# A change to a kernel

A Trainium2 kernel in Tile. Each change is traced through the code before it is run; then its result is given, and at the end why.

## The inputs

From the reference program:

~~~python
D_MODEL = 4096
BATCH = 1
SEQ = 256
DEPTH = 1
CHUNK = 64
N_LEFT_CHUNKS = 8
BAND = N_LEFT_CHUNKS + 1
A_WIDTH = D_MODEL // 2
A_HEAD_DIM = 128
A_HEADS = A_WIDTH // A_HEAD_DIM
REL_MAX = 128
REL_SIZE = REL_MAX + CHUNK
B_WIDTH = D_MODEL - A_WIDTH
POOL_WINDOWS = (2, 4, 8, 16)
B_GROUPS = len(POOL_WINDOWS)
B_GROUP_DIM = B_WIDTH // B_GROUPS
MIX_WIDTH = A_WIDTH + B_WIDTH
IN_COLS = 4 * A_WIDTH + 2 * B_WIDTH
XA_HEADS = 4
XA_HEAD_DIM = D_MODEL // 16
XA_WIDTH = XA_HEADS * XA_HEAD_DIM
N_MEM = 256
EPS = 1e-6
NEG_INF = -1e30
kernel_name = "hybrid_chunked_attn_multiscale_pool_block"
_drawn_inputs = setup_inputs
def setup_inputs(seed: int = 0) -> dict:
    key = jax.random.key(seed)
    ks = jax.random.split(key, 18)
    f32 = jnp.float32
    def nrm(k, shape, scale):
        return jax.random.normal(k, shape, f32) * scale
    def gain(k, shape):
        return 1.0 + 0.05 * jax.random.normal(k, shape, f32)
    return {
        "x": nrm(ks[0], (BATCH, SEQ, D_MODEL), 1.0),
        "mem": nrm(ks[1], (BATCH, N_MEM, D_MODEL), 1.0),
        "g_mix_pre": gain(ks[2], (DEPTH, D_MODEL)),
        "w_in": nrm(ks[3], (DEPTH, D_MODEL, IN_COLS), D_MODEL ** -0.5),
        "rel_bias": nrm(ks[4], (DEPTH, A_HEADS, REL_SIZE), 0.5),
        "w_pool": nrm(ks[5], (DEPTH, B_GROUPS, B_GROUP_DIM, B_GROUP_DIM), B_GROUP_DIM ** -0.5),
        "pool_scale": gain(ks[6], (DEPTH, B_WIDTH)),
        "w_out": nrm(ks[7], (DEPTH, MIX_WIDTH, D_MODEL), MIX_WIDTH ** -0.5),
        "g_mix_post": gain(ks[8], (DEPTH, D_MODEL)),
        "g_xa_pre": gain(ks[9], (DEPTH, D_MODEL)),
        "g_mem": gain(ks[10], (DEPTH, D_MODEL)),
        "w_xq": nrm(ks[11], (DEPTH, D_MODEL, XA_WIDTH), D_MODEL ** -0.5),
        "w_xk": nrm(ks[12], (DEPTH, D_MODEL, XA_WIDTH), D_MODEL ** -0.5),
        "w_xv": nrm(ks[13], (DEPTH, D_MODEL, XA_WIDTH), D_MODEL ** -0.5),
        "w_xo": nrm(ks[14], (DEPTH, XA_WIDTH, D_MODEL), XA_WIDTH ** -0.5),
        "g_xa_post": gain(ks[15], (DEPTH, D_MODEL)),
    }
def setup_inputs(seed=0):
    import zlib
    import numpy as np
    out = dict(_drawn_inputs(seed))
    spreads = {}
    factors = {}
    for name, (base, spread) in spreads.items():
        noise = np.random.default_rng([zlib.crc32(name.encode()), seed]).standard_normal(out[name].shape)
        drawn = base * np.exp(spread * noise) if base else spread * noise
        out[name] = __import__('jax').numpy.asarray(drawn.astype(out[name].dtype))
    for name, factor in factors.items():
        out[name] = (out[name] * factor).astype(out[name].dtype)
    return out
~~~

## The kernel

This version passes the check below. Parts that the changes do not touch are left out, as marked.

~~~python
from contextlib import ExitStack
import numpy as np
import concourse.bass as bass
import concourse.tile as tile
from concourse import mybir
from concourse._compat import with_exitstack
from concourse.masks import make_identity
F32 = mybir.dt.float32
F32R = mybir.dt.float32r
AF = mybir.ActivationFunctionType
OP = mybir.AluOpType
AX = mybir.AxisListType
P = 128
S = 256
D = 4096
KT = D // P
NH = 16
HD = 128
XH = 4
XHD = 256
CHUNK = 64
REL_MAX = 128
EPS = 1e-6
SUB = 1024
WINDOWS = (2, 4, 8, 16)
NEG_INF = -1e30
G_MIX_PRE, G_MIX_POST, G_XA_PRE, G_MEM, G_XA_POST = 0, 32, 64, 96, 128
POOL_SCALE = 160
INV_COUNT = 176
NVEC = INV_COUNT + 4 * 16
XO_HEAD = 6
TAIL = 8
PAIRS = ([p for g in range(4) for p in (("A", g), ("B", g))] + [("U", g) for g in range(4)]
         + [("O", m) for m in range(4)])
DIRECT = (("A", 0), ("O", 0))
FAST = {"in": (2, 4, 6, 8, 10, 12, 14), "out": (2, 4, 6, 8, 10, 12, 14)}
QUADS = KT // 2
POOL_AT = {7: 0, 9: 2}
def stage_of(pair):
    return "first" if pair == ("A", 0) else "out" if pair[0] == "O" else "in"
def fast_quads(pair):
    if pair in DIRECT:
        return ()
    f = FAST[stage_of(pair)]
    return tuple(c for c in f if c > 7) if pair == ("B", 0) else f
def plain_late(pair):
    return pair[0] == "O" or pair == ("B", 0)
def strips(pair):
    kind, j = pair
    a, b = {"A": (32, 48), "B": (0, 16), "U": (64, 80), "O": (0, 4)}[kind]
    w = 8 if kind == "O" else 4
    return [[o + w * j + c for c in range(4)] for o in (a, b)]
def plan():
    def cols(kind, c):
        return [[(kind, c, 8 * s + i) for i in range(8)] for s in range(KT // 8)]
    def strip(kind, g, k):
        return [(kind, g, k), (kind, g, k + 1)]
    def pool(g, c):
        return [[("pool", g, c + j, i) for j in range(2) for i in range(4)]]
    subs, meta = [], []
    def put(new):
        subs.extend(new)
        meta.extend([None] * len(new))
    for i, pair in enumerate(PAIRS):
        kind = "out" if pair[0] == "O" else "in"
        n1, n2 = strips(pair)
        for o in range(QUADS):
            if o in POOL_AT and i and PAIRS[i - 1][0] == "U":
                put(pool(PAIRS[i - 1][1], POOL_AT[o]))
            for half in range(2):
                subs.append([(kind, c, 2 * o + half) for c in n1 + n2])
                meta.append((pair, o, half))
    for k in range(0, KT, 2):
        put([[("xk", k)], [("xk", k + 1)], strip("xv", 0, k)])
# ... lines 75 to 85 left out
def stream_order():
    return plan()[0]
@with_exitstack
def block_kernel(ctx: ExitStack, tc: tile.TileContext, x, mem, ws, relb, vecs, out):
# ... lines 90 to 92 left out
    WB = 5
    RAWB = 4
    MB = 6
    const = ctx.enter_context(tc.tile_pool(name="const", bufs=1))
    wpool = ctx.enter_context(tc.tile_pool(name="wpool", bufs=1))
    com = ctx.enter_context(tc.tile_pool(name="com", bufs=1))
    scratch = ctx.enter_context(tc.tile_pool(name="scratch", bufs=1, space=bass.MemoryType.DRAM))
    psum = ctx.enter_context(tc.tile_pool(name="psum", bufs=1, space=bass.MemoryType.PSUM))
# ... lines 101 to 103 left out
    def bank(name):
        tag = free_banks.pop(0)
        t = psum.tile([P, 512], F32, tag=tag, name=name)
        owner[id(t)] = (tag, t)
        return t
    def done(t):
        free_banks.append(owner.pop(id(t))[0])
    def buf(tag, shape, name, dtype=F32, bufs=1):
        return com.tile(shape, dtype, tag=tag, name=name, bufs=bufs)
    tasks, firsts = {}, {}
    def at(i, f, *a):
        tasks.setdefault(i, []).append((f, a))
    def first_at(i, f, *a):
        firsts.setdefault(i, []).append((f, a))
    def pairs(ap):
        return ap.rearrange("p (a b) -> p a b", b=S)
    def tiles(ap):
        return ap.rearrange("p (a b) -> p a b", b=P)
    def tok(t):
        return slice(t * P, t * P + P)
    V, A, T_ = nc.vector, nc.scalar, nc.tensor
    tt = buf("T", [P, 1536], "tt")
    ev = {k: buf(f"e_{k}", [P, 512], f"e_{k}") for k in ("t", "u2", "u3", "c")}
    raws, Hs, Ls = {}, {}, {}
    held = {}
    def load_sub(s, cuts=1):
        if s < n:
            raws[s] = wpool.tile([P, SUB], F32, tag="raw", name="raw", bufs=RAWB)
            w = SUB // cuts
            for j in range(cuts):
                nc.sync.dma_start(raws[s][:, j * w:j * w + w], ws[s][:, j * w:j * w + w])
    def piece(src, cuts=1, to=None):
        w = src.shape[1]
        if to:
            h, l = to()
        else:
            h = wpool.tile([P, SUB], F32R, tag="wh", name="wh", bufs=WB)[:, :w]
            l = wpool.tile([P, SUB], F32R, tag="wl", name="wl", bufs=WB)[:, :w]
        for j in range(cuts):
            c = slice(j * w // cuts, (j + 1) * w // cuts)
            A.copy(h[:, c], src[:, c])
            V.tensor_sub(l[:, c], src[:, c], h[:, c].bitcast(F32))
        return h, l
    def fast(s):
        m = meta[s]
        return m[1] in fast_quads(m[0])
    def split_sub(s, cuts=1):
        Hs[s], Ls[s] = piece(raws.pop(s), cuts, held.get(s))
        load_sub(s + RAWB)
    def quad_sums(s):
        r1, r2 = raws[s], raws[s + 1]
        V.tensor_sub(tt[:, 0:512], r2[:, 512:], r1[:, 512:])
        V.tensor_sub(r1[:, 512:], r1[:, 512:], r1[:, :512])
    def quad_split(s):
        r1, r2 = raws.pop(s), raws.pop(s + 1)
        w = Hs[s] = {}
        w["b2"] = piece(r2)
        w["b1"] = piece(r1)
        t2 = tt[:, 512:1024]
        V.tensor_sub(t2, r2[:, 512:], r1[:, 512:])
        V.tensor_sub(tt[:, 1024:1536], r2[:, :512], t2)
        load_sub(s + RAWB)
        load_sub(s + RAWB + 1)
    def quad_rest(s):
        Hs[s]["t3"] = piece(tt[:, 0:1024])
        Hs[s]["t4"] = piece(tt[:, 1024:1536])
    jobs = {}
    for s in range(n):
        m = meta[s]
        wide = m and m[0] not in DIRECT
        if wide and fast(s):
            if m[2] == 0:
                for j, f in enumerate((quad_sums, quad_split, quad_rest)):
                    jobs.setdefault(s - 3 + j, []).append((f, (s,)))
        else:
            i = s - (2 if wide and m[1] > fast_quads(m[0])[0] else 3)
            jobs.setdefault(i, []).append((split_sub, (s, 1 if s else 2)))
    def split_act(dst, src, g):
        A.activation(dst[0], src, AF.Copy, scale=g)
        V.scalar_tensor_tensor(dst[1], src, g, dst[0].bitcast(F32), op0=OP.mult, op1=OP.subtract)
    def split_copy(h, l, src):
        A.copy(h, src)
        V.tensor_sub(l, src, h.bitcast(F32))
    class Rms:
        def __init__(self, name, acc, sqs, dg, R):
            self.name, self.acc, self.sqs, self.dg, self.R = name, acc, sqs, dg, R
            self.fresh, self.sq, self.i = True, None, 0
        def square(self, src):
            if self.fresh:
                A.activation(pairs(self.acc), src, AF.Square)
                self.fresh = False
            else:
                self.sq = pairs(self.sqs[self.i % 2])[:, :src.shape[1], :]
                self.i += 1
                A.activation(self.sq, src, AF.Square)
        def add(self):
            if self.sq is not None:
                a = pairs(self.acc)
                V.tensor_add(a, a, self.sq)
                self.sq = None
        def sums(self):
            self.p = bank("ms")
            src = pairs(self.acc)
            for t in range(2):
                for j in range(2):
                    T_.matmul(self.p[:, t:t + 1], src[:, j, tok(t)], ones[:, 0:1], start=t + j == 0, stop=j == 1,
                              skip_group_check=True)
        def root(self, src=None):
            v = const.tile([P, 2], F32, name=f"v_{self.name}")
            V.tensor_scalar(v, self.p[:, 0:2] if src is None else src, 1.0 / D, EPS, op0=OP.mult, op1=OP.add)
            if src is None:
                done(self.p)
            self.r = const.tile([P, 2], F32, name=f"r_{self.name}")
            nc.gpsimd.tensor_tensor(out=self.r, in0=v, in1=half, op=OP.pow)
            if self.dg is not None:
                V.tensor_mul(tiles(self.dg), ident[:, None, :].to_broadcast([P, 2, P]),
                             self.r[:, :, None].to_broadcast([P, 2, P]))
        def spread(self):
            self.q = bank("mr")
            T_.matmul(self.q[:, :S], ones, self.dg, start=True, stop=True)
        def keep(self):
            A.copy(self.R, self.q[:, :S])
            done(self.q)
        def all_at(self, i):
            at(i, self.sums)
            first_at(i + 1, self.root)
            if self.dg is not None:
                at(i + 2, self.spread)
                first_at(i + 3, self.keep)
    def mm_cols(acc, H, L, kk, X, first, last):
        w = slice(kk * P, kk * P + P)
        T_.matmul(acc, H[:, w], X, start=first, stop=last, skip_group_check=True)
        T_.matmul(acc[:, :S], L[:, w], X[:, :S], start=False, stop=last, skip_group_check=True)
    def mm_block(acc, xs, w, first, last):
        T_.matmul(acc, xs[0], w[0], start=first, stop=False)
        T_.matmul(acc, xs[1], w[0], start=False, stop=False)
        T_.matmul(acc, xs[0], w[1], start=False, stop=last)
    def mm_tokens(accs, H, L, w, X, first, last):
        for t in range(2):
            mm_block(accs[t], (X[:, tok(t)], X[:, S + t * P:S + t * P + P]), (H[:, w], L[:, w]), first, last)
    def gather(acc, dst, t):
        A.copy(t, acc[:, S:])
        V.tensor_add(dst, acc[:, :S], t)
        done(acc)
    accs = {}
    where = {}
    slot, first_slot, end_slot = {}, {}, {}
    for i, s in enumerate(subs):
        if meta[i]:
            slot[meta[i]] = i
            first_slot.setdefault(meta[i][0], i)
            end_slot[meta[i][0]] = i + 1
            continue
        for t in s:
            where.setdefault(t[:-1], {})[t[-1]] = i
    def begin(*key):
        return min(where[key].values())
    def end(*key):
        return max(where[key].values())
    HOME = {}
    APART = "in", 14
    for stage, units, homes in (
            ("in", (6, 7), (("Fb1", (0, 1, 3, 5)), ("Fb2", (7, 9)), ("Fa1", (2, 4, 6, 11, 13)),
                            ("Fa2", (8, 10, 12, 15, 14)))),
            ("out", (4, 8), (("Fb1", (0, 1, 2, 4)), ("Fb2", (3, 5, 7)), ("Fa1", (6, 8, 9, 10, 11)),
                             ("Fa2", (12, 13, 14, 15))))):
        for tag, cs in homes:
            o = 0
            for c in cs:
                HOME[stage, c] = tag, o, units[c in FAST[stage] and (stage, c) != APART]
                o += HOME[stage, c][2]
    for c in range(QUADS):
        HOME["first", c] = f"Fa{1 + c // 8}", 4 * (c % 8), 4
    forms = {tag: buf(tag, [P, 256 * u], tag, dtype=F32R)
             for tag, u in (("Fa1", 33), ("Fa2", 33), ("Fb1", 24), ("Fb2", 12))}
    PLACE = {
        "in": ("A12", "A22", "S4", "S1", "S2", "S3", "A11"),
        "out": ("A11", "A21", "A12", "A22", "S4", "S1", "S2", "S3"),
    }
    extra = {}
    def block(stage, c):
        tag, o, u = HOME[stage, c]
        f = forms[tag][:, 256 * o:256 * (o + u)]
        return tiles(f[:, :u * P]), tiles(f[:, u * P:])
    def unit(pair, c, half, name):
        stage = stage_of(pair)
        h, l = block(stage, c)
        if stage != "first" and c in FAST[stage]:
            if name in ("X1", "X2"):
                name = f"A{name[1]}{half + 1}"
            if stage == "in" and (name == "A21" or name == "A11" and (stage, c) == APART):
                return extra[c, name]
            u = PLACE[stage].index(name)
        else:
            u = ("X1", "X2", "D").index(name) + (3 if stage == "in" else 2) * half
        return h[:, u, :], l[:, u, :]
    def sums_of(a11, a21, a12, a22, dst):
        V.tensor_add(dst[:, 1, :], a21, a22)
        V.tensor_sub(dst[:, 2, :], dst[:, 1, :], a11)
        V.tensor_sub(dst[:, 3, :], a11, a21)
        V.tensor_sub(dst[:, 0, :], a12, dst[:, 2, :])
    def products(pair, o, half):
        if pair in DIRECT:
            return (("c11", "X1", 0), ("c21", "X2", 0), ("c12", "X1", 1), ("c22", "X2", 1))
        if o in fast_quads(pair):
            if half == 0:
                return (("P2", "A12", ("b2", 0)), ("P3", "S4", ("b2", 1)), ("P1", "A11", ("b1", 0)),
                        ("P5", "S1", ("b1", 1)))
            return ("P7", "S3", ("t3", 0)), ("P6", "S2", ("t3", 1)), ("P4", "A22", ("t4", 0))
        if plain_late(pair):
            return ("P2", "X1", 0), ("P4", "X2", 0), ("P3", "X1", 1), ("Q", "X2", 1)
        return ("P2", "X1", 0), ("P4", "X2", 0), ("P3", "D", 1), ("P5", "X2", 1)
    left = {}
    for pair in PAIRS:
        for o in range(QUADS):
            for half in range(2):
                for k, _, _ in products(pair, o, half):
                    left[pair, k] = left.get((pair, k), 0) + 1
    open_banks = {}
    def mm_pair(i):
        pair, o, half = meta[i]
        if fast(i):
            w = Hs.pop(i - 1) if half else Hs[i]
        else:
            w = Hs.pop(i), Ls.pop(i)
        for k, xname, wn in products(pair, o, half):
            key = pair, k
            start = key not in open_banks
            if start:
                open_banks[key] = bank(k)
            left[key] -= 1
            if fast(i):
# ... lines 336 to 339 left out
            c = slice(512 * wn, 512 * wn + 512)
            mm_block(open_banks[key], unit(pair, o, half, xname), (h[:, c], l[:, c]), start, left[key] == 0)
    def take(pair, k):
        assert left[pair, k] == 0
        b = open_banks.pop((pair, k))
        done(b)
        return b
    def result(pair):
        names = ("t", "u3", "u2", "c") if plain_late(pair) else ("t", "c", "u2", "u3")
        return dict(zip(("c11", "c21", "c12", "c22"), (ev[k] for k in names)))
    def early(pair):
        t, u2, u3, c = ev["t"], ev["u2"], ev["u3"], ev["c"]
        A.copy(t, take(pair, "P1"))
        V.tensor_add(u2, t, take(pair, "P6"))
        V.tensor_add(u3, u2, take(pair, "P7"))
        if plain_late(pair):
            p5 = take(pair, "P5")
            V.tensor_add(u2, u2, p5)
            V.tensor_add(c, u3, p5)
    def late1(pair):
        r, t, u2, u3, c = result(pair), ev["t"], ev["u2"], ev["u3"], ev["c"]
        if pair in DIRECT:
            for j, k in enumerate(("c11", "c21")):
                A.activation(r[k], take(pair, k), AF.Copy, scale=rx.r[:, j:j + 1] if pair == ("A", 0) else 1.0)
            return
        V.tensor_add(t, t, take(pair, "P2"))
        V.tensor_add(r["c21"], u3, take(pair, "P4"))
    def late2(pair):
        r, t, u2, u3, c = result(pair), ev["t"], ev["u2"], ev["u3"], ev["c"]
        if pair in DIRECT:
            for j, k in enumerate(("c12", "c22")):
                A.activation(r[k], take(pair, k), AF.Copy, scale=rx.r[:, j:j + 1] if pair == ("A", 0) else 1.0)
        elif plain_late(pair):
# ... lines 373 to 379 left out
    def turn(pair, k, dst, scale=1.0):
        src, p = result(pair)[k], bank("tn")
        for c in range(4):
            T_.transpose(p[:, c * P:(c + 1) * P], src[:, c * P:(c + 1) * P], ident)
        if scale == 1.0:
            A.copy(dst, tiles(p))
        else:
            A.activation(dst, tiles(p), AF.Copy, scale=scale)
        done(p)
    def gate(pair, k):
        g, th = result(pair)[k], hd["x7"][:, 512:]
        A.activation(th, g, AF.Tanh, scale=0.5)
        V.scalar_tensor_tensor(g, th, 1.0, g, op0=OP.add, op1=OP.mult)
    for pair in PAIRS:
        if pair not in DIRECT:
            at(slot[pair, fast_quads(pair)[-1], 1] + 1, early, pair)
        e = end_slot[pair]
        at(e, late1, pair)
        at(e + 1, late2, pair)
    xch = {}
    hd = {"x7": buf("X7", [P, 1024], "x7"), "x6": buf("X6", [P, 1024], "x6")}
    rx = Rms("x", ev["t"], (ev["u2"], ev["u3"]), hd["x7"][:, 0:256], hd["x7"][:, 256:512])
    def load_x(c, key, eng=None):
        xch[key, c] = pairs(tt[:, 512 * (c % 3):512 * (c % 3) + 512])
        (eng or nc.sync).dma_start(xch[key, c], x[c])
    def x_prep(c):
        h, l = block("first", c)
        for j in range(2):
            k = 2 * c + j
            split_act((h[:, 2 * j:2 * j + 2, :], l[:, 2 * j:2 * j + 2, :]), tiles(xch[0, c][:, j, :]),
                      gv[:, G_MIX_PRE + k:G_MIX_PRE + k + 1])
    def x_stat(c):
        rx.square(xch.pop((0, c)))
        rx.add()
    rx.all_at(KT // 2 - 1)
    def x_forms(c):
        src = xch.pop((1, c))
        ft = tiles(hd["ft"][c % 2])
        R = tiles(rx.R)
        spots = ((6, 8), (0, 2)) if c in FAST["in"] else ((0, 2), (3, 5))
        for j in range(2):
            k = 2 * c + j
            a, b = spots[j]
            V.scalar_tensor_tensor(ft[:, a:b, :], tiles(src[:, j, :]), gv[:, G_MIX_PRE + k:G_MIX_PRE + k + 1], R,
                                   op0=OP.mult, op1=OP.mult)
        if c in FAST["in"]:
            sums_of(ft[:, 6, :], ft[:, 7, :], ft[:, 0, :], ft[:, 1, :], ft[:, 2:6, :])
        else:
            q = ft[:, :6, :].rearrange("p (k f) b -> p k f b", f=3)
            V.tensor_sub(q[:, :, 2, :], q[:, :, 0, :], q[:, :, 1, :])
    def x_split(c):
        ft = tiles(hd["ft"][c % 2])
        h, l = block("in", c)
        split_copy(h, l, ft[:, :h.shape[1], :])
        if ("in", c) == APART:
            e = hd["x5"][:, 0, 256:512]
            extra[c, "A11"] = e[:, :P], e[:, P:]
            split_copy(*extra[c, "A11"], ft[:, 6, :])
        if c in FAST["in"] and c not in fast_quads(("B", 0)):
            j = FAST["in"].index(c)
            e = hd["extra"][:, 256 * j:256 * j + 256]
            extra[c, "A21"] = e[:, :P], e[:, P:]
            split_copy(*extra[c, "A21"], ft[:, 7, :])
    def x_buffers():
        hd["ft"] = [buf(tag, [P, 1024], "ft") for tag in ("X2", "X3")]
        hd["extra"] = buf("X4", [P, 1024], "extra", dtype=F32R)
        hd["x5"] = buf("X5", [P, 2, 512], "x5", dtype=F32R)
    first = KT // 2 + 3
    at(first - 3, x_buffers)
    for c in range(QUADS):
        i = first + (3 * c) // 2
        at(i - 3, load_x, c, 1)
        first_at(i, x_forms, c)
    for c in range(QUADS):
        first_at(first + (3 * c) // 2 + 1, x_split, c)
    def a_gates(hg):
        gate(("A", hg), "c12")
        gate(("A", hg), "c22")
    def a_keep(hg):
        r = result(("A", hg))
        if hg == 0:
            vs = buf("X0", [P, 1024], "vs", dtype=F32R)
            hd["vs"] = vs[:, :512], vs[:, 512:]
            hd["sg"] = buf("X1", [P, 4, S], "sg")
        split_copy(*hd["vs"], r["c11"])
        A.copy(hd["x6"][:, :512], r["c21"])
    def a_turn(hg, t):
        turn(("A", hg), ("c12", "c22")[t], hd["sg"][:, :, tok(t)], 0.5)
    def b_turn(hg, j):
        if hg == 0:
            hd["qk"[j]] = buf(("X2", "X3")[j], [P, 4, S], "qk"[j])
        for t in range(2):
            turn(("B", hg), f"c{t + 1}{j + 1}", hd["qk"[j]][:, :, tok(t)])
    def head_bias(h):
        nc.sync.dma_start(hd["x6"][:, 512:896], relb[h])
    def head_qk_split(h):
        if "hl" not in hd:
            hd["hl"] = buf("X4", [P, 2, 512], "ahl", dtype=F32R)
            hd["ql"] = hd["x5"][:, 0, :256]
        d, q = hd["hl"], hd["ql"]
        split_copy(d[:, 0, :S], d[:, 0, S:], hd["k"][:, h % 4, :])
        split_copy(q[:, :P], q[:, P:], hd["q"][:, h % 4, P:])
    def mm3(o, w, wl, x, xl, start, stop):
        T_.matmul(o, w, x, start=start, stop=False, skip_group_check=True)
        T_.matmul(o, w, xl, start=False, stop=False, skip_group_check=True)
        T_.matmul(o, wl, x, start=False, stop=stop, skip_group_check=True)
    def head_scores(h):
        p, d, q = bank("sc"), hd["hl"], hd["ql"]
        T_.matmul(p[:, 0:P], hd["q"][:, h % 4, 0:P], hd["k"][:, h % 4, 0:P], start=True, stop=False,
                  skip_group_check=True)
        mm3(p[:, P:384], q[:, :P], q[:, P:], d[:, 0, :S], d[:, 0, S:], False, True)
        hd["s", h] = p
    parts = (slice(0, P), slice(P, 384))
    def head_max(h):
        e, p = hd["x7"][:, :384], hd.pop(("s", h))
        V.scalar_tensor_tensor(e, p[:, :384], HD ** -0.5, hd["x6"][:, 512:896], op0=OP.mult, op1=OP.add)
        done(p)
        st = buf("st", [P, 8], "st", bufs=2)
        for t, c in enumerate(parts):
            V.reduce_max(st[:, t:t + 1], e[:, c], axis=AX.X)
        V.tensor_scalar(st[:, 2:4], st[:, 0:2], -1.0, None, op0=OP.mult)
        hd["p", h] = e, st
    def head_exp(h):
        e, st = hd["p", h]
        for t, c in enumerate(parts):
            A.activation(e[:, c], e[:, c], AF.Exp, bias=st[:, 2 + t:3 + t], accum_out=st[:, 4 + t:5 + t])
    def head_soft(h):
        e, st = hd.pop(("p", h))
        V.reciprocal(st[:, 6:8], st[:, 4:6])
        for t, c in enumerate(parts):
            A.activation(e[:, c], e[:, c], AF.Copy, scale=st[:, 6 + t:7 + t])
        hd["p", h] = e
    def head_turn(h):
        p, e = bank("pt"), hd.pop(("p", h))
        for j in range(3):
            T_.transpose(p[:, j * P:(j + 1) * P], e[:, j * P:(j + 1) * P], ident)
        hd["pt", h] = p
    def head_turned(h):
        p = hd.pop(("pt", h))
        A.copy(hd["x7"][:, 128:512], p[:, :384])
        done(p)
    def head_pt_split(h):
        split_copy(hd["hl"][:, 1, :S], hd["hl"][:, 1, S:], hd["x7"][:, 128:384])
    def head_att(h):
        p, vs, d = bank("at"), hd["vs"], hd["hl"]
        c = slice((h % 4) * P, (h % 4) * P + P)
        mm3(p[:, :S], vs[0][:, c], vs[1][:, c], d[:, 1, :S], d[:, 1, S:], True, False)
        T_.matmul(p[:, P:S], hd["x6"][:, c], hd["x7"][:, 384:512], start=False, stop=True, skip_group_check=True)
        hd["at", h] = p
    yd = scratch.tile([QUADS, P, 2, S], F32, name="yd")
    def head_y(h):
        p = hd.pop(("at", h))
        y = hd["sg"][:, h % 4, :]
        V.tensor_mul(y, p[:, :S], y)
        done(p)
    def y_store(kt, src, j):
        nc.sync.dma_start(yd[kt // 2][:, kt % 2, :], hd[src][:, j, :])
    for hg in range(4):
        e = end_slot["A", hg]
        at(e + (3 if hg else 11), a_gates, hg)
        at(e + (6 if hg else 13), a_keep, hg)
        for t in range(2):
            at(e + (10 if hg else 13) + 2 * t, a_turn, hg, t)
        e = end_slot["B", hg]
        at(e + 2, b_turn, hg, 0)
        at(e + 3, b_turn, hg, 1)
        for j in range(4):
            h, o = 4 * hg + j, e + 6 + 7 * j
            at(o - 3, head_bias, h)
            at(o - 2, head_qk_split, h)
            at(o, head_scores, h)
            first_at(o + 1, head_max, h)
            at(o + 2, head_exp, h)
            first_at(o + 3, head_soft, h)
            at(o + 5, head_turn, h)
            first_at(o + 6, head_turned, h)
            at(o + 6, head_pt_split, h)
            at(o + 9, head_att, h)
            at(o + 10, head_y, h)
            at(o + 12, y_store, h, "sg", j)
    pg = {}
    def pool_u(g):
        if g == 0:
            for k, tag in (("u", "X2"), ("w", "X3")):
                pg[k] = buf(tag, [P, 4, S + 16], k)
                V.memset(pg[k][:, :, 0:16], 0.0)
            pg["d"] = [hd["hl"], None]
        for t in range(2):
            turn(("U", g), f"c{t + 1}1", pg["u"][:, :, 16 + t * P:16 + t * P + P])
    def pool_sum(g, b, j):
        step, o = 1 << j, 2 * (1 - j % 2)
        src = pg["w"][:, o:o + 2, :] if j else pg["u"][:, 2 * b:2 * b + 2, :]
        o = 2 * (j % 2)
        V.tensor_add(pg["w"][:, o:o + 2, 16:], src[:, :, 16:], src[:, :, 16 - step:S + 16 - step])
    def pool_d(g, b):
        u = pg["u"][:, 2 * b:2 * b + 2, :]
        o = 2 * (g % 2)
        w = pg["w"][:, o:o + 2, :]
        f = buf("f", [P, 2, 16], "f")
        ic = gv[:, INV_COUNT + 16 * g:INV_COUNT + 16 * g + 16][:, None, :].to_broadcast([P, 2, 16])
        V.tensor_mul(f, w[:, :, 16:32], ic)
        d = w[:, :, 16:]
        V.scalar_tensor_tensor(d, d, 1.0 / WINDOWS[g], u[:, :, 16:], op0=OP.mult, op1=OP.subtract)
        V.tensor_sub(d[:, :, 0:16], f, u[:, :, 16:32])
        if b and g in (0, 3):
            pg["d"][1] = buf("X5" if g else "X0", [P, 2, 512], "d1", dtype=F32R)
        hl = pg["d"][b]
        A.copy(hl[:, :, :S], d)
    def pool_rest(g, b):
        hl, o = pg["d"][b], 2 * (g % 2)
        V.tensor_sub(hl[:, :, S:], pg["w"][:, o:o + 2, 16:], hl[:, :, :S].bitcast(F32))
    def pool_turn(g, t):
        turn(("U", g), ("c12", "c22")[t], hd["sg"][:, :, tok(t)], 0.5)
    def pool_y(g, c):
        p = accs.pop(("pool", g, c))
        for j in range(2):
            y = hd["sg"][:, c + j, :]
            k = POOL_SCALE + 4 * g + c + j
            V.scalar_tensor_tensor(y, p[:, j * S:j * S + S], gv[:, k:k + 1], y, op0=OP.mult, op1=OP.mult)
        done(p)
    for g in range(4):
        e = end_slot["U", g]
        at(e + 2, pool_u, g)
        for b in range(2):
            i = e + 3 + 4 * b
            for j in range(g + 1):
                at(i + j // 2, pool_sum, g, b, j)
            at(i + 2, pool_d, g, b)
            at(i + 3, pool_rest, g, b)
            at(e + 3 + 2 * b, gate, ("U", g), ("c12", "c22")[b])
# ... lines 610 to 615 left out
    def load_y(c):
        if c < 4 and c % 2 == 0:
            hd["yin", c // 2] = buf(("X0", "X6")[c // 2], [P, 2, 2, S], "yin")
        ych[c] = hd["yin", c % 4 // 2][:, c % 2, :, :]
        nc.sync.dma_start(ych[c], yd[c])
    def y_sums(c):
        u = ych[c].rearrange("p a (t b) -> p (a t) b", b=P)
        ych[c] = [u]
        if c in FAST["out"]:
            t = tiles(tt[:, 512 * (c // 2 % 2):512 * (c // 2 % 2) + 512])
            sums_of(u[:, 0, :], u[:, 1, :], u[:, 2, :], u[:, 3, :], t)
            ych[c].append(t)
    def y_round(c):
        for j, t in enumerate(ych[c]):
            A.copy(block("out", c)[0][:, 4 * j:4 * j + 4, :], t)
    def y_rest(c):
        h, l = block("out", c)
        for j, t in enumerate(ych.pop(c)):
            V.tensor_sub(l[:, 4 * j:4 * j + 4, :], t, h[:, 4 * j:4 * j + 4, :].bitcast(F32))
    for c in range(QUADS):
# ... lines 636 to 641 left out
    ssq = const.tile([P, 2, 8], F32, name="ssq")
    def x2(k, m=1):
        return x2t[k // 4][:, k % 4:k % 4 + m, :]
    def o_turn(m, s):
        if m == 0 and s == 0:
            x2t.extend(buf(f"X{j}", [P, 4, S], f"x2_{j}") for j in range(8))
        for t in range(2):
            turn(("O", m), f"c{t + 1}{s + 1}", x2t[2 * m + s][:, :, tok(t)])
    def o_sq(m, s):
        for t in range(2):
            b = result(("O", m))[f"c{t + 1}{s + 1}"]
            A.activation(b, b, AF.Square, accum_out=ssq[:, t, 2 * m + s:2 * m + s + 1])
# ... lines 654 to 658 left out
    e_out = end_slot["O", 3] - 1
    ry = Rms("y", None, None, tt[:, 768:1024], ev["c"][:, 0:256])
    def y_root():
        s = const.tile([P, 2], F32, name="s_y")
        V.reduce_sum(s, ssq, axis=AX.X)
        ry.root(s)
# ... lines 665 to 668 left out
    def late_buffers():
        lc = late["lc"] = buf("Fb1", [P, 6144], "lc")
        late["k"] = [pairs(lc[:, 1024 * j:1024 * j + 1024]) for j in range(2)]
        late["v"] = [pairs(lc[:, 2048 + 1024 * j:2048 + 1024 * j + 1024]) for j in range(2)]
        late["qe"] = pairs(lc[:, 4096:5120]).rearrange("p (a b) c -> p a (b c)", b=2)
        late["xt"] = [lc[:, 5120 + 512 * j:5120 + 512 * j + 512] for j in range(2)]
        rm.acc, rm.sqs = lc[:, 3072:3584], (lc[:, 3584:4096], lc[:, 4096:4608])
        late["m"] = buf("Fb2", [P, MB, 512], "mhl", dtype=F32R)
    mch, mHL = {}, {}
    rm = Rms("m", None, None, None, None)
    count = [0]
    def load_m(c, j):
        if j and c % 4 > 1:
            mch[c] = pairs(ev[("u2", "u3")[c % 2]])
        else:
            mch[c] = late["v"][j][:, 2 * (c % 2):2 * (c % 2) + 2, :]
        nc.sync.dma_start(mch[c], mem[c])
    def m_prep(kt, stat):
        mHL[kt] = late["m"][:, count[0] % MB, :]
        count[0] += 1
        split_act((mHL[kt][:, :S], mHL[kt][:, S:]), mch[kt // 2][:, kt % 2, :], gv[:, G_MEM + kt:G_MEM + kt + 1])
        if kt % 2:
            c = mch.pop(kt // 2)
            if stat:
                rm.square(c)
    def m_pass(slots, home, stat=False):
        for kt, i, j in slots:
            if kt % 2 == 0:
                at(j, load_m, kt // 2, home)
            at(i, m_prep, kt, stat)
            if stat and kt % 2:
                at(i + 1, rm.add)
    uses = sorted(where["xk",].items())
    at(uses[0][1] - 8, late_buffers)
    m_pass([(k, i - 3, i - 6) for k, i in uses], 0, True)
    rm.all_at(uses[-1][1])
    m_pass([(k, i - 2, i - 6) for k, i in sorted(where["xv", 1].items())], 1)
    kv = {}
    def xk_keep(j):
        a = accs["xk",][j]
        kv["kt"] = late["xt"][j % 2]
        A.activation(kv["kt"], a, AF.Copy, scale=rm.r[:, j // 2:j // 2 + 1])
        done(a)
    def xk_turn(j):
        t, s = divmod(j, 2)
        p = bank("kp")
        for c in range(4):
            T_.transpose(p[:, c * P:(c + 1) * P], kv["kt"][:, c * P:(c + 1) * P], ident)
        A.copy(late["k"][s][:, :, tok(t)], tiles(p))
        done(p)
    def xv_keep(s):
        for t, a in enumerate(accs.pop(("xv", s))):
            A.activation(late["v"][s][:, 2 * t:2 * t + 2, :], pairs(a), AF.Copy, scale=rm.r[:, t:t + 1])
            done(a)
# ... lines 723 to 729 left out
    def h2HL(k):
        return h2[k // 16][:, k % 16, :]
    def load_x2(c):
        t = late["k"][c // 2 % 2]
        for j in range(2):
            x2c[c + j] = t[:, 2 * j:2 * j + 2, :]
            nc.sync.dma_start(x2c[c + j], x[c + j])
    def x2_sum(c):
        if c == 0:
            for j in range(2):
                h2[j] = buf(f"Fa{j + 1}", [P, 16, 512], "h2HL", dtype=F32R)
        for k in (2 * c, 2 * c + 1):
            V.scalar_tensor_tensor(x2(k)[:, 0, :], x2(k)[:, 0, :], gv[:, G_MIX_POST + k:G_MIX_POST + k + 1], ry.R,
                                   op0=OP.mult, op1=OP.mult)
        V.tensor_add(x2(2 * c, 2), x2(2 * c, 2), x2c.pop(c))
    def x2_split(c):
        r2.square(x2(2 * c, 2))
        for k in (2 * c, 2 * c + 1):
            split_act((h2HL(k)[:, :S], h2HL(k)[:, S:]), x2(k)[:, 0, :], gv[:, G_XA_PRE + k:G_XA_PRE + k + 1])
        r2.add()
# ... lines 750 to 759 left out
    def scaled(key, dst, R):
        s = tt[:, 512:768]
        gather(accs.pop(key), s, tt[:, 0:256])
        V.tensor_mul(dst, s, R.R)
    def xq_keep(c):
        scaled(("xq", c), late["qe"][:, 0, (c % 2) * S:(c % 2) * S + S], r2)
    sc = XHD ** -0.5
    def xa_scores(h):
        p, q, k = bank("xs"), pairs(late["qe"][:, 0, :]), late["k"][h // 2]
        for i in range(2):
            for j in range(2):
                T_.matmul(p[:, i * S:(i + 1) * S], q[:, j, i * P:(i + 1) * P], k[:, 2 * (h % 2) + j, :],
                          start=j == 0, stop=j == 1)
        xa["s", h] = p
    def xa_max(h):
        xa["st"] = buf("st", [P, 8], "xst", bufs=2)
        V.reduce_max(xa["st"][:, 0:2], pairs(xa["s", h]), axis=AX.X)
        V.tensor_scalar(xa["st"][:, 2:4], xa["st"][:, 0:2], -sc, None, op0=OP.mult)
    def xa_exp(h):
        p, e, st = xa.pop(("s", h)), pairs(late["qe"][:, 1, :]), xa["st"]
        for i in range(2):
            A.activation(e[:, i, :], p[:, i * S:(i + 1) * S], AF.Exp, bias=st[:, 2 + i:3 + i], scale=sc,
                         accum_out=st[:, 4 + i:5 + i])
        done(p)
        xa["e", h] = e, st
    def xa_soft(h):
        e, st = xa.pop(("e", h))
        V.reciprocal(st[:, 6:8], st[:, 4:6])
        for i in range(2):
            V.tensor_scalar(e[:, i, :], e[:, i, :], st[:, 6 + i:7 + i], None, op0=OP.mult)
        xa["p", h] = e
    def xa_turn(h):
        p, e = bank("xt"), xa.pop(("p", h))
        for j in range(2):
            for i in range(2):
                T_.transpose(p[:, j * S + i * P:j * S + (i + 1) * P], e[:, i, j * P:(j + 1) * P], ident)
        xa["pt", h] = p
    def xa_turned(h):
        t, p = pairs(late["xt"][h % 2]), xa.pop(("pt", h))
        A.copy(t, pairs(p))
        done(p)
        xa["pt", h] = t
    def xa_att(h):
        p, t = bank("xat"), xa.pop(("pt", h))
        for d in range(2):
            for j in range(2):
                v = late["v"][h // 2][:, 2 * j + h % 2, d * P:(d + 1) * P]
                T_.matmul(p[:, d * S:(d + 1) * S], v, t[:, j, :], start=j == 0, stop=j == 1)
        xa["at", h] = p
    def xa_out(h):
        if h == 0:
            xa["o"] = buf("Fa2", [P, 16, 512], "xoHL", dtype=F32R)
        a = xa.pop(("at", h))
        p, o = pairs(a), xa["o"][:, 2 * h:2 * h + 2, :]
        A.copy(o[:, :, :S], p)
        V.tensor_sub(o[:, :, S:], p, o[:, :, :S].bitcast(F32))
        done(a)
# ... lines 817 to 836 left out
    for h in (2, 3):
        at(e + 2, xa_att, h)
        first_at(e + 3, xa_out, h)
    rz = Rms("z", tt[:, 1024:1536], (ev["u2"], ev["u3"]), None, None)
    y2 = {}
    def xo_keep(c):
        if c == 0:
            y2["y"] = buf("Fa1", [P, KT, S], "y2")
        gather(accs.pop(("xo", c)), y2["y"][:, c, :], tt[:, 256 * (c % 2):256 * (c % 2) + 256])
    def xo_sq(c):
        rz.square(y2["y"][:, c:c + 2, :])
    def xo_add(c):
        rz.add()
        for k in (c, c + 1):
            V.tensor_scalar(y2["y"][:, k, :], y2["y"][:, k, :], gv[:, G_XA_POST + k:G_XA_POST + k + 1], None,
                            op0=OP.mult)
    first_tail = KT - TAIL
# ... lines 854 to 859 left out
    def hold_upper(j):
        r = xa["o"][:, 8 + 4 * j:12 + 4 * j, :].rearrange("p a b -> p (a b)")
        return r[:, :SUB], r[:, SUB:]
    def hold_forms():
        r = buf("Fb2", [P, 2, SUB], "wtail", dtype=F32R)
        return r[:, 0, :], r[:, 1, :]
    for j in range(2):
# ... lines 867 to 869 left out
    zs = const.tile([P, 2, 2], F32, name="zs")
    def tail_base():
        rz.sums()
        z["base"] = const.tile([P, 2], F32, name="z_base")
        V.tensor_scalar(z["base"], rz.p[:, 0:2], 1.0 / D, EPS, op0=OP.mult, op1=OP.add)
        done(rz.p)
    def tail_stat(t, j):
        A.activation(ev["u2"], accs["xo", j, t] if t and j else ev["tc"[j]], AF.Square, accum_out=zs[:, t, j:j + 1])
        b = z["b"] = z["base"][:, t:t + 1] if j == 0 else z["b"]
        v = const.tile([P, 1], F32, name=f"v_z{t}{j}")
        V.tensor_scalar(v, zs[:, t, j:j + 1], 1.0 / D, b, op0=OP.mult, op1=OP.add)
        z["b"] = v
    def tail_root(t):
        r = z["r", t] = const.tile([P, 1], F32, name=f"r_z{t}")
        nc.gpsimd.tensor_tensor(out=r, in0=z["b"], in1=half[:, 0:1], op=OP.pow)
        V.tensor_scalar(tt[:, 768:896], ident, r[:, 0:1], None, op0=OP.mult)
    def tail_spread(t):
        z["q", t] = bank("mr")
        T_.matmul(z["q", t][:, :P], ones, tt[:, 768:896], start=True, stop=True)
    def tail_copy(t, j):
        a = accs.pop(("xo", j, t))
        A.copy(ev["tc"[j]], a)
        done(a)
    def tail_turn(t, j):
        p = z["p", j] = bank("tn")
        for c in range(4):
            T_.transpose(p[:, c * P:(c + 1) * P], ev["tc"[j]][:, c * P:(c + 1) * P], ident)
    def tail_gain(t, j):
        p = z.pop(("p", j))
        for c in range(4):
            k = first_tail + 4 * j + c
            V.tensor_scalar(y2["y"][:, k, tok(t)], p[:, c * P:(c + 1) * P], gv[:, G_XA_POST + k:G_XA_POST + k + 1],
                            None, op0=OP.mult)
        done(p)
    def tail_scale(t, a, b):
        y = y2["y"][:, a:b, tok(t)]
        V.tensor_mul(y, y, z["q", t][:, :P][:, None, :].to_broadcast([P, b - a, P]))
        if b == (first_tail if t else KT):
            done(z["q", t])
    def tail_out(t, eng, a, b):
        y = y2["y"][:, a:b, tok(t)]
        eng.tensor_add(y, y, x2(a, b - a)[:, :, tok(t)])
        (nc.scalar if t and eng is nc.gpsimd else nc.sync).dma_start(out[:, a:b, tok(t)], y)
    def tail_last(j):
        a, e = accs.pop(("xo", j, 1), None), ev["tc"[j]]
        A.activation(e, e if a is None else a, AF.Copy, scale=z["r", 1])
        if a is not None:
            done(a)
    def tail_end(j):
        p = z.pop(("p", j))
        a = first_tail + 4 * j
        for c in range(4):
            V.scalar_tensor_tensor(y2["y"][:, a + c, tok(1)], p[:, c * P:(c + 1) * P],
                                   gv[:, G_XA_POST + a + c:G_XA_POST + a + c + 1], x2(a + c)[:, 0, tok(1)],
                                   op0=OP.mult, op1=OP.add)
        done(p)
        nc.sync.dma_start(out[:, a:a + 4, tok(1)], y2["y"][:, a:a + 4, tok(1)])
# ... lines 927 to 962 left out
    def mm_tail(i):
        t = int(i >= n)
        s = i - t * TAIL
        j, k = divmod(s - (n - TAIL), TAIL // 2)
        if k == 0:
            accs["xo", j, t] = bank("xo")
        for kk in range(2):
            X, w = xa["o"][:, 2 * k + kk, :], slice(512 * kk, 512 * kk + 512)
            mm_block(accs["xo", j, t], (X[:, tok(t)], X[:, S + t * P:S + t * P + P]), (Hs[s][:, w], Ls[s][:, w]),
                     k + kk == 0, k == TAIL // 2 - 1 and kk == 1)
    def mm_pool(key, H, L, kk, kt):
        c = key[2]
        if c % 2 == 0 and kt == 0:
            accs[key] = bank("pool")
        acc = accs["pool", key[1], c - c % 2][:, S * (c % 2):S * (c % 2) + S]
        X, w = pg["d"][kt // 2][:, kt % 2, :], slice(kk * P, kk * P + P)
        for j, (a, b) in enumerate(((H, X[:, :S]), (H, X[:, S:]), (L, X[:, :S]))):
            T_.matmul(acc, a[:, w], b, start=kt + j == 0, stop=kt == 3 and j == 2, skip_group_check=True)
    def mm(i):
# ... lines 982 to 985 left out
        H, L = Hs.pop(i), Ls.pop(i)
        for kk, t in enumerate(subs[i]):
# ... lines 988 to 999 left out
            else:
                if kind == "xq":
                    X = h2HL(kt)
                else:
                    X = xa["o"][:, kt, :]
                mm_cols(accs[key], H, L, kk, X, first, last)
    gv = const.tile([P, NVEC], F32, name="gv")
# ... lines 1007 to 1013 left out
    ident = const.tile([P, P], F32, name="ident")
    make_identity(nc, ident)
    ones = const.tile([P, P], F32, name="ones")
    V.memset(ones, 1.0)
    half = const.tile([P, 2], F32, name="half")
    V.memset(half, -0.5)
    A.activation(const.tile([P, 2], F32, name="warm"), half, AF.Exp)
# ... lines 1021 to 1044 left out
    def cols(a):
        return np.ascontiguousarray(a.reshape(a.shape[0] // P, P, -1))
# ... lines 1047 to 1051 left out
    tiles = {"in": w_in, "out": w_out, "xq": w_xq, "xo": w_xo}
# ... lines 1053 to 1070 left out
def bias_tiles(rel_bias):
    def tile_of(q0, nk):
        q, k = q0 + np.arange(P)[:, None], np.arange(nk)[None, :]
        b = rel_bias[0][:, np.clip(q - k, -(CHUNK - 1), REL_MAX) + CHUNK - 1]
        return np.where((k // CHUNK <= q // CHUNK)[None], b, np.float32(NEG_INF))
    return np.ascontiguousarray(np.concatenate([tile_of(0, P), tile_of(P, S)], axis=2).astype(np.float32))
def kernel(**inputs):
# ... lines 1078 to 1080 left out
    def tokens(a):
        t = a[0].T.reshape(KT // 2, 2, P, S)
        return np.ascontiguousarray(t.transpose(0, 2, 1, 3))
# ... lines 1084 to 1098 left out
    args = [nc.dram_tensor(k, a.shape, mybir.dt.from_np(a.dtype), kind="ExternalInput").ap() for k, a in arrays.items()]
    args.append(nc.dram_tensor("out_dram", (P, KT, S), F32, kind="ExternalOutput").ap())
# ... lines 1101 to 1106 left out
~~~

## The check

Each version is built for the chip and then run in the instruction-level simulator with its race detector on. The run must end, and the outputs must be finite and agree with the reference within bounds. A version can fail by a data race, a semaphore race, a deadlock, NaN or inf, wrong values, a read of memory that it has not written, or a refusal by the build. The simulator fills memory that was never written with NaN and refuses most reads of bytes that still belong to an earlier tile. Tile gives a tile its slot at its first write; tiles of one tag take their slots in the order in which the code first writes them, while other ready work may be reordered; a deadlock over slots is found when the kernel is built. The race detector takes semaphore waits and drains, with what follows from them, as order. Queue order serves between TensorE's matmuls and transposes, except in the row-tile case below; on another engine it does not order a compute instruction's write after an earlier compute instruction's read, whatever the distance. It also counts as data races, when nothing orders them, two engines on one PSUM bank and 32-partition quadrant, reads included; two matmuls from different row tiles of one tiling mode into one bank and quadrant; and two Pool instructions in which different Q7 cores both read or both write the same 16 partitions, the cores being counted from each operand's start partition. A wait on an engine's compute instruction covers its earlier compute instructions. Most reads of SBUF or PSUM bytes last written under another tensor's name are refused, padding included.

## Change 1, to the kernel above

~~~diff
--- before.py
+++ after.py
@@ -42,7 +42,11 @@
     if pair in DIRECT:
         return ()
     f = FAST[stage_of(pair)]
-    return tuple(c for c in f if c > 7) if pair == ("B", 0) else f
+    if pair == ("B", 0):
+        return tuple(c for c in f if c > 7)
+    if pair in (("U", 1), ("U", 2), ("U", 3)):
+        return tuple(c for c in f if c != 6)
+    return f
 def plain_late(pair):
     return pair[0] == "O" or pair == ("B", 0)
 def strips(pair):
@@ -262,6 +266,8 @@
         return max(where[key].values())
     HOME = {}
     APART = "in", 14
+    EXTRA = {(2, "A21"): ("X4", 0), (4, "A21"): ("X4", 1), (6, "A21"): ("X5", 0), (6, "D1"): ("X5", 1),
+             (14, "A11"): ("X5", 2)}
     for stage, units, homes in (
             ("in", (6, 7), (("Fb1", (0, 1, 3, 5)), ("Fb2", (7, 9)), ("Fa1", (2, 4, 6, 11, 13)),
                             ("Fa2", (8, 10, 12, 15, 14)))),
@@ -291,7 +297,9 @@
         if stage != "first" and c in FAST[stage]:
             if name in ("X1", "X2"):
                 name = f"A{name[1]}{half + 1}"
-            if stage == "in" and (name == "A21" or name == "A11" and (stage, c) == APART):
+            if name == "D":
+                name = ("S3", "D1")[half]
+            if (c, name) in extra:
                 return extra[c, name]
             u = PLACE[stage].index(name)
         else:
@@ -431,19 +439,18 @@
         ft = tiles(hd["ft"][c % 2])
         h, l = block("in", c)
         split_copy(h, l, ft[:, :h.shape[1], :])
-        if ("in", c) == APART:
-            e = hd["x5"][:, 0, 256:512]
-            extra[c, "A11"] = e[:, :P], e[:, P:]
-            split_copy(*extra[c, "A11"], ft[:, 6, :])
-        if c in FAST["in"] and c not in fast_quads(("B", 0)):
-            j = FAST["in"].index(c)
-            e = hd["extra"][:, 256 * j:256 * j + 256]
-            extra[c, "A21"] = e[:, :P], e[:, P:]
-            split_copy(*extra[c, "A21"], ft[:, 7, :])
+        for k, (name, u) in enumerate((("A21", 7), ("A11", 6), ("D1", 2))):
+            if (c, name) in EXTRA:
+                tag, o = EXTRA[c, name]
+                e = hd[tag][:, 256 * o:256 * o + 256]
+                extra[c, name] = e[:, :P], e[:, P:]
+                if name == "D1":
+                    V.tensor_sub(ft[:, u, :], ft[:, 0, :], ft[:, 1, :])
+                split_copy(*extra[c, name], ft[:, u, :])
     def x_buffers():
         hd["ft"] = [buf(tag, [P, 1024], "ft") for tag in ("X2", "X3")]
-        hd["extra"] = buf("X4", [P, 1024], "extra", dtype=F32R)
-        hd["x5"] = buf("X5", [P, 2, 512], "x5", dtype=F32R)
+        for tag in ("X4", "X5"):
+            hd[tag] = buf(tag, [P, 1024], "extra", dtype=F32R)
     first = KT // 2 + 3
     at(first - 3, x_buffers)
     for c in range(QUADS):
@@ -458,11 +465,10 @@
     def a_keep(hg):
         r = result(("A", hg))
         if hg == 0:
-            vs = buf("X0", [P, 1024], "vs", dtype=F32R)
-            hd["vs"] = vs[:, :512], vs[:, 512:]
+            hd["v"] = buf("X0", [P, 512], "v"), hd["x6"][:, :512]
             hd["sg"] = buf("X1", [P, 4, S], "sg")
-        split_copy(*hd["vs"], r["c11"])
-        A.copy(hd["x6"][:, :512], r["c21"])
+        for t in range(2):
+            A.copy(hd["v"][t], r[f"c{t + 1}1"])
     def a_turn(hg, t):
         turn(("A", hg), ("c12", "c22")[t], hd["sg"][:, :, tok(t)], 0.5)
     def b_turn(hg, j):
@@ -472,22 +478,10 @@
             turn(("B", hg), f"c{t + 1}{j + 1}", hd["qk"[j]][:, :, tok(t)])
     def head_bias(h):
         nc.sync.dma_start(hd["x6"][:, 512:896], relb[h])
-    def head_qk_split(h):
-        if "hl" not in hd:
-            hd["hl"] = buf("X4", [P, 2, 512], "ahl", dtype=F32R)
-            hd["ql"] = hd["x5"][:, 0, :256]
-        d, q = hd["hl"], hd["ql"]
-        split_copy(d[:, 0, :S], d[:, 0, S:], hd["k"][:, h % 4, :])
-        split_copy(q[:, :P], q[:, P:], hd["q"][:, h % 4, P:])
-    def mm3(o, w, wl, x, xl, start, stop):
-        T_.matmul(o, w, x, start=start, stop=False, skip_group_check=True)
-        T_.matmul(o, w, xl, start=False, stop=False, skip_group_check=True)
-        T_.matmul(o, wl, x, start=False, stop=stop, skip_group_check=True)
     def head_scores(h):
-        p, d, q = bank("sc"), hd["hl"], hd["ql"]
-        T_.matmul(p[:, 0:P], hd["q"][:, h % 4, 0:P], hd["k"][:, h % 4, 0:P], start=True, stop=False,
-                  skip_group_check=True)
-        mm3(p[:, P:384], q[:, :P], q[:, P:], d[:, 0, :S], d[:, 0, S:], False, True)
+        p, q, k = bank("sc"), hd["q"][:, h % 4, :], hd["k"][:, h % 4, :]
+        T_.matmul(p[:, 0:P], q[:, 0:P], k[:, 0:P], start=True, stop=False, skip_group_check=True)
+        T_.matmul(p[:, P:384], q[:, P:], k, start=False, stop=True, skip_group_check=True)
         hd["s", h] = p
     parts = (slice(0, P), slice(P, 384))
     def head_max(h):
@@ -516,15 +510,15 @@
         hd["pt", h] = p
     def head_turned(h):
         p = hd.pop(("pt", h))
-        A.copy(hd["x7"][:, 128:512], p[:, :384])
+        if h == 0:
+            hd["t"] = buf("X4", [P, 384], "ptc")
+        A.copy(hd["t"], p[:, :384])
         done(p)
-    def head_pt_split(h):
-        split_copy(hd["hl"][:, 1, :S], hd["hl"][:, 1, S:], hd["x7"][:, 128:384])
     def head_att(h):
-        p, vs, d = bank("at"), hd["vs"], hd["hl"]
+        p, v, t = bank("at"), hd["v"], hd["t"]
         c = slice((h % 4) * P, (h % 4) * P + P)
-        mm3(p[:, :S], vs[0][:, c], vs[1][:, c], d[:, 1, :S], d[:, 1, S:], True, False)
-        T_.matmul(p[:, P:S], hd["x6"][:, c], hd["x7"][:, 384:512], start=False, stop=True, skip_group_check=True)
+        T_.matmul(p[:, :S], v[0][:, c], t[:, :S], start=True, stop=False, skip_group_check=True)
+        T_.matmul(p[:, P:S], v[1][:, c], t[:, S:], start=False, stop=True, skip_group_check=True)
         hd["at", h] = p
     yd = scratch.tile([QUADS, P, 2, S], F32, name="yd")
     def head_y(h):
@@ -546,14 +540,12 @@
         for j in range(4):
             h, o = 4 * hg + j, e + 6 + 7 * j
             at(o - 3, head_bias, h)
-            at(o - 2, head_qk_split, h)
             at(o, head_scores, h)
             first_at(o + 1, head_max, h)
             at(o + 2, head_exp, h)
             first_at(o + 3, head_soft, h)
             at(o + 5, head_turn, h)
             first_at(o + 6, head_turned, h)
-            at(o + 6, head_pt_split, h)
             at(o + 9, head_att, h)
             at(o + 10, head_y, h)
             at(o + 12, y_store, h, "sg", j)
@@ -563,7 +555,7 @@
             for k, tag in (("u", "X2"), ("w", "X3")):
                 pg[k] = buf(tag, [P, 4, S + 16], k)
                 V.memset(pg[k][:, :, 0:16], 0.0)
-            pg["d"] = [hd["hl"], None]
+            pg["d"] = [None, None]
         for t in range(2):
             turn(("U", g), f"c{t + 1}1", pg["u"][:, :, 16 + t * P:16 + t * P + P])
     def pool_sum(g, b, j):
@@ -581,8 +573,8 @@
         d = w[:, :, 16:]
         V.scalar_tensor_tensor(d, d, 1.0 / WINDOWS[g], u[:, :, 16:], op0=OP.mult, op1=OP.subtract)
         V.tensor_sub(d[:, :, 0:16], f, u[:, :, 16:32])
-        if b and g in (0, 3):
-            pg["d"][1] = buf("X5" if g else "X0", [P, 2, 512], "d1", dtype=F32R)
+        if g == 0 or b and g == 3:
+            pg["d"][b] = buf("X5" if g else ("X4", "X0")[b], [P, 2, 512], f"d{b}", dtype=F32R)
         hl = pg["d"][b]
         A.copy(hl[:, :, :S], d)
     def pool_rest(g, b):
~~~

### Trace

1. The diff, hunk by hunk.
 - `fast_quads`: ("U", 1), ("U", 2) and ("U", 3) lose quad 6. This alters `fast(s)`, `jobs`, `products` and `left`.
 - `EXTRA`: a table of (quad, name) to a 256-column place in tag X4 or X5.
 - `unit`: "D" of a fast quad becomes "S3" or "D1". The test `stage == "in" and (...)` becomes `(c, name) in extra`.
 - `x_split`: fills `extra` from the table; D1 is made in `ft[:, 2, :]`.
 - `x_buffers`: X4 and X5 each get one [P, 1024] F32R tile.
 - `a_keep`: v becomes an fp32 pair, X0 [P, 512] and `x6[:, :512]`.
 - Heads: `head_qk_split`, `mm3` and `head_pt_split` go, and the products run on unsplit fp32. The turned probabilities go to a new X4 tile, "ptc".
 - Pool: `pg["d"]` starts empty; d0 takes X4 and d1 takes X0 at g = 0, then X5 for b = 1 at g = 3.

2. Quad 6 of U1..U3. Neither `plain_late` nor fast, so each half issues `("P2", "X1", 0), ("P4", "X2", 0), ("P3", "D", 1), ("P5", "X2", 1)`. Does every name resolve? Half 0 gives A11, A21 and S3; half 1 gives A12, A22 and D1. `PLACE["in"]` holds A11 at 6, S3 at 5, A12 at 0 and A22 at 1, while A21 and D1 come from `extra` at X5 places 0 and 1. S3 is `a11 - a21`, the half-0 difference; D1 is `ft[0] - ft[1]`, that is A12 minus A22. They match the non-fast definition of D.

3. Does writing D1 to `ft[:, 2, :]` spoil S4? `split_copy(h, l, ft[:, :h.shape[1], :])` comes earlier in the code and reads S4 first; the D1 subtraction is a later write of the same tile, which the framework's dependency tracking orders after those reads. `x_forms(8)` refills that buffer later in the same way. Closed by that order.

4. Scheduling of the changed quad. `jobs`: subs with quad 6 now take `split_sub` at `s - 2`, because 6 > `fast_quads(m[0])[0]` = 2. The split pops `raws[s]` and loads `s + 4`, the same depth as quads 5 and 7. `left` is counted from `products`, so P1, P6 and P7 lose one trip and P2..P5 keep a positive count. `early` still hangs on quad 14. The bodies of `plan` and `mm_pair` are partly left out; the printed arithmetic agrees.

5. Place arithmetic in `EXTRA`. X4 uses columns 0..511 and X5 columns 0..767 of 1024. Nothing overlaps: X5 place 0 is (6, A21), 1 is (6, D1), 2 is (14, A11). Each is written by its own `split_copy` before the first "in" pair that reads it.

6. The heads. Scores: `q[:, 0:P]` by `k[:, 0:P]` opens the bank with start; `q[:, P:]` by `k` (256 columns) fills 128..383 with start=False. The Trainium skill, on PSUM, says a matmul without the first flag overwrites where the bit is clear, and the first matmul cleared the whole bank for all 128 rows. So the columns are fresh. Attention: `v[0]` by `t[:, :S]` starts, then `v[1]` by `t[:, S:]` (columns 256..383) adds into 128..255. The old second factor was `x7[:, 384:512]`, also a copy of `p[:, 256:384]`. Same product, both operands fp32. Closed.

7. v. `hd["v"][0]` gets c11 and `hd["v"][1]` gets c21, the two token halves, as before. Both are written by ScalarE into fp32 SBUF tiles. Legal.

8. Pool. At g = 0, b = 0 makes d0 in X4 and b = 1 makes d1 in X0; at g = 3, b = 1 makes X5. g = 1 and 2 reuse them. Each is written by `A.copy(hl[:, :, :S], d)` and then `pool_rest` before any pool matmul. X0's "v" is last read by the final `head_att`. No empty entry is read.

9. Lifetime of the X4 "extra" tile. Intended readers: A21 of quads 2 and 4, read by ("B", 0). Next tiles of tag X4: "ptc", first written by `head_turned(0)` at B0's end + 12; then d0, then `x2_4`. If B0 is the last reader, the order holds. Is it?

10. Who reaches `extra` now? The old line was `if stage == "in" and (name == "A21" or ...)`. The new one is `if (c, name) in extra:` with only `stage != "first" and c in FAST[stage]` around it. `stage_of` returns "out" for the O pairs, and `FAST["out"]` is also (2, 4, ..., 14). The dictionary is filled before the "out" stage is traced and no printed line empties it.
 Run ("O", 0): it is in `DIRECT`, so `products` gives X1 and X2 for every quad. At c = 2, half 0, X2 becomes A21, and `(2, "A21") in extra` is true. The matmul is issued with `extra[2, "A21"]`, columns 0..255 of the X4 "extra" tile, not with `PLACE["out"].index("A21")` = 1 of its own block. The same happens at c = 4 (X4) and c = 6 (X5).
 At c = 14, ("O", 0) half 0 and the P1 products of ("O", 1..3) name A11, which is `(14, "A11")` in X5. So the out product reads stale "in" operands in several places.

11. What does that late reader do to the slots? A tile's release depends on all its accessors, so "extra" of X4 is not released until the O0 matmuls of quads 2 and 4 are done. `buf` uses bufs=1, so "ptc" needs that very slot for its first write, `A.copy(hd["t"], p[:, :384])` in `head_turned(0)`.
 `head_att(0)` reads "ptc", and `head_y` turns its result into y. `y_store` sends it to `yd`; `load_y`, `y_sums` and `y_round` build the "out" blocks for the head quads. O0 accumulates from those blocks. For instance the c21 chain of O0 (one bank, all quads, opened at c = 0) starts from `block("out", 0)`, made from `yd[0]`, which holds heads 0 and 1. The quad 2 matmul follows it in that accumulation.

12. The ring closes: "ptc" waits for the release of "extra"; that release waits for O0's quad 2 matmul; that matmul follows O0's quad 0, which waits for head 0's y; head 0's y waits for `head_att(0)`, which waits for "ptc". No reordering of ready work opens it, since every link is data or a slot. X5 adds a second ring: d1 at g = 3 waits for an "extra" that ("O", 3) still reads at quad 14, while U3's pool output feeds the out blocks.

13. Would wrong values or a stale read come first? Had it run, the out product would have used the wrong A21 and A11. But a deadlock over slots is found at the build, before any simulated read.

14. Weighing. The quad 6 algebra, fp32 heads and pool buffers close. The lost stage test in `unit` is certain on every schedule and keeps the X4 and X5 "extra" tiles alive into the out stage while later tiles of those tags feed that stage. The forecast is a build that finds a cycle of waits; a refused stale read or wrong values are the lesser alternatives, should the late access be treated otherwise.

Verdict before the run: it deadlocks (chance of passing: 3 in 100).

### Result

The version deadlocked.

~~~text
DeadlockException: Deadlock detected!
Tile ptc_1919 (needed by I-1920, InstTensorCopy from kernel.py::515) is waiting for a slot of tag 'X4' of pool 'com' (bufs=1); all of that tag's slots are held by extra_559.
Tile raw_1925 (needed by I-1926, InstDMACopy from kernel.py::138) is waiting for a slot of tag 'raw' (without tag= or offset=, a tile's tag is its name) of pool 'wpool' (bufs=4); all of that tag's slots are held by raw_1832, raw_1855, raw_1878, raw_1880.
Tile sc_1947 (needed by I-1948, InstMatmult from kernel.py::483) is waiting for a slot of tag 'b6' of pool 'psum' (bufs=1); all of that tag's slots are held by pt_1903.
If the tiles on a line above must be live at the same time, raise bufs= for their tag or give some of them another tag.
  line 1093, in kernel: with tile.TileContext(nc) as tc:
~~~

## Trying a fix

Steps 10 to 12 found it: ptc_1919 waits for tag X4, held by extra_559, which O0 still names through `if (c, name) in extra:`. The raw_1925 and sc_1947 lines likely follow. Restoring the stage test there also frees X5, mending both rings and the wrong operands.

~~~diff
--- before.py
+++ after.py
@@ -300,5 +300,5 @@
             if name == "D":
                 name = ("S3", "D1")[half]
-            if (c, name) in extra:
+            if stage == "in" and (c, name) in extra:
                 return extra[c, name]
             u = PLACE[stage].index(name)
~~~

The O pairs again take A21 and A11 from `PLACE["out"]`, so X4's "extra" ends with B0's quad 4, before "ptc", and X5's ends with U3's quad 14, before d1. No space is added. What the deadlock may have hidden is the first simulated run of the fp32 heads, D1 and the plain quad 6; their order and algebra close from the printed lines, so only left-out lines and the value bounds weigh against it. Chance of passing: 90 in 100.

The patched version passed the check.

The pass confirms that the restored stage test removes the deadlock and that nothing hidden behind it fails the check; the patched version was not run on a chip. The patch cures the fault for the check: the out products read their own blocks again. It adds no order and gives up no part of the change. The X5 ring and the two later message lines were not tested apart. No other printed place needs mending.

## Why change 1 failed

By the rules of Tile, a tile is released only after all its accessors, and with bufs=1 the next tile of its tag can make its first write only then. A late reader that itself depends on that next tile therefore closes a cycle. Before the change, `stage == "in" and (...)` kept the out stage from naming the `extra` tiles at all.

On a chip. The build stops while the instructions are being ordered, so no program exists and nothing reaches a chip.

The trace in hindsight. The forecast was right. Step 10 decided it by finding the lost stage test; steps 11 and 12 turned the late reader into the ring behind the deadlock. The message settles the X4 holder and waiter. It does not show the second ring of step 12, on X5, which rests partly on left-out lines; the restored stage test removes its late readers in the patched version. Step 13's wrong operands were never run, and the patched version lacks them. Step 4 leaned on `mm_pair` and `plan`, partly left out; the pass of the patched version bears out the plain quad 6, the fp32 heads and the pool buffers together, none of them alone.

To carry over. When a lookup guarded by a stage or phase test is rewritten as a bare key test in a table, list every later caller that can form the same key. Check whether such a late read takes the wrong operand, and whether it holds a slot that a later tile of the tag needs while that later tile must feed the caller.
